# A change to a kernel

A Trainium2 kernel in raw Bass. Each change is traced through the code before it is run; then its result is given, and at the end why.

## The inputs

From the reference program:

~~~python
D_MODEL = 1024
BATCH = 1
SEQ = 512
DEPTH = 1
DEC_BATCH = 8
DEC_SEQ = 1
PAST_LEN = 2048
PAGE_SIZE = 128
NSA_HEADS = 8
NSA_KV_HEADS = 2
NSA_HD = 64
NSA_GROUP = NSA_HEADS // NSA_KV_HEADS
NSA_SCALE = NSA_HD ** -0.5
CMP_BLOCK = 32
CMP_STRIDE = 16
CMP_HID = 128
SEL_BLOCK = 64
SEL_TOP = 16
WINDOW = 512
SEL_Q_BLOCK = 64
WIN_Q_BLOCK = 128
FORCE_SCORE = 1e9
GDN_HEADS = 4
GDN_DK = 128
GDN_DV = 128
CONV_W = 4
GDN_CHUNK = 64
MEM_TOKENS = 256
MEM_HEADS = 4
MEM_HD = 128
MEM_SCALE = MEM_HD ** -0.5
D_FF = 4 * D_MODEL
ROPE_THETA = 10000.0
EPS = 1e-6
Q_NSA = NSA_HEADS * NSA_HD
KV_NSA = NSA_KV_HEADS * NSA_HD
GDN_QK = GDN_HEADS * GDN_DK
GDN_V = GDN_HEADS * GDN_DV
CONV_DIM = 2 * GDN_QK + GDN_V
MEM_Q = MEM_HEADS * MEM_HD
N_BRANCH = 3
IN_SPLITS = (Q_NSA, 6 * KV_NSA, 3 * NSA_HEADS, CONV_DIM, GDN_HEADS, GDN_HEADS, GDN_V, MEM_Q, N_BRANCH * D_MODEL)
IN_DIM = sum(IN_SPLITS)
kernel_name = 'hybrid_nsa_gdn_memory_decoder_step'
~~~

The reference program's inputs, by name, type and shape:

~~~text
x_prompt: float32 [1, 512, 1024]
x_sample: float32 [8, 1, 1024]
cache_cmp_kv: float32 [160, 128, 2, 2, 64]
cache_sel_kv: float32 [160, 128, 2, 2, 64]
cache_win_kv: float32 [8, 512, 2, 2, 64]
state_gdn: float32 [8, 4, 128, 128]
state_gdn_conv: float32 [8, 3, 1536]
cache_mem_kv: float32 [8, 256, 2, 4, 128]
page_table: int32 [8, 16]
mem_prompt: float32 [1, 256, 1024]
g_mix: float32 [1024]
w_in: float32 [1024, 6944]
nsa_q_norm: float32 [64]
nsa_k_norm: float32 [3, 64]
cmp_pe: float32 [2, 32, 64]
cmp_w1: float32 [2, 2048, 128]
cmp_w2: float32 [2, 128, 64]
gdn_conv_w: float32 [4, 1536]
gdn_A_log: float32 [4]
gdn_dt_bias: float32 [4]
gdn_o_norm: float32 [128]
g_mem: float32 [1024]
w_mem_kv: float32 [1024, 1024]
mem_q_norm: float32 [128]
mem_k_norm: float32 [128]
w_br_nsa: float32 [512, 1024]
w_br_gdn: float32 [512, 1024]
w_br_mem: float32 [512, 1024]
w_out: float32 [1024, 1024]
g_ffn: float32 [1024]
w_ff1: float32 [1024, 4096]
w_ff2: float32 [4096, 1024]
~~~

## The kernel

This version passes the check below. Parts that the changes do not touch are left out, as marked.

~~~python
from contextlib import ExitStack
import numpy as np
import concourse.bass as bass
from concourse import mybir
F32 = mybir.dt.float32
I32 = mybir.dt.int32
F32R = mybir.dt.float32r
ALU = mybir.AluOpType
ACT = mybir.ActivationFunctionType
AX = mybir.AxisListType.X
P = 128
DM = 1024
SEQ = 512
NB = 8
NT = SEQ + NB
TT = SEQ // P
HALF = NT // 2
WCOLS = 256
WM = WCOLS // P
# ... lines 20 to 23 left out
NH, NG, HD = 8, 2, 64
HPG = NH // NG
CB, CS = 32, 16
NCMP = PAST // CS - 1
PCMP = SEQ // CS - 1
NSEL = PAST // 64 + 1
WIN = 512
GH, GD = 4, 128
MT, MH, MD = 256, 4, 128
CONV = 3 * GH * GD
CC = CONV // P
DFF = 4 * DM
# ... lines 36 to 38 left out
C_Q, C_KV, C_GN, C_GDN, C_B, C_A, C_Z, C_QM, C_GB, C_END = (
# ... lines 40 to 43 left out
def tok_col(c):
    return c if c < C_GDN else c - (C_B - C_GDN)
def rows(t):
    return P if t < TT else NB
def shape_constants():
# ... lines 49 to 64 left out
    half = HD // 2
# ... lines 66 to 72 left out
    same = (r[:, None] // 32 == r[None, :] // 32) & (h[:, None] // HPG == h[None, :] // HPG) & (h[:, None] < NH) & (h[None, :] < NH)
# ... lines 74 to 80 left out
    return np.concatenate([np.asarray(v, np.float32) for v in parts.values()], 1), at
class Count:
    def __init__(self, sem):
        self.sem, self.n = sem, 0
    def inc(self, ins, k=1):
        ins.then_inc(self.sem, k)
        self.n += k
        return self.n
class Chain(Count):
    def __init__(self, sem, eng):
        super().__init__(sem)
        self.eng = eng
    def step(self, ins):
        self.inc(ins)
        self.eng.wait_ge(self.sem, self.n)
class Steps:
    def __init__(self, sem, names):
        self.sem, self.names, self.n = sem, names, 0
    def done(self, ins, name, t):
        assert self.names[self.n % len(self.names)] == name and self.n // len(self.names) == t, (name, t, self.n)
        ins.then_inc(self.sem, 1)
        self.n += 1
# ... lines 103 to 108 stand in the diff
        self.stack = ExitStack()
        self.const_dram, self.const_at = CONST
    def sb(self, name, shape):
        n, at = -(-int(np.prod(shape[1:])) // 8) * 8, 0
        for a, b in sorted(self.taken.values()):
            if at + n <= a:
                break
            at = max(at, b)
        assert at + n <= self.words and name not in self.taken, (name, at, n, self.taken)
        self.taken[name] = (at, at + n)
        return self.view(name, shape, F32)
    def view(self, name, shape, dtype):
        self.tensors += 1
        t = self.nc.alloc_sbuf_tensor_at(f"{name}_{self.tensors}", shape, dtype, offset=self.base + 4 * self.taken[name][0])
        return t[tuple(slice(0, n) for n in shape)]
    def sbr(self, name, shape):
        if name not in self.taken:
            self.sb(name, shape)
        return self.view(name, shape, F32R)
    def free(self, *names):
        for n in names:
# ... lines 130 to 135 stand in the diff
            if k == name:
                return self.vecs[:, c:c + n]
            c += n
    def C(self, name, a=None, b=None):
        off, n = self.const_at[name]
        a, b = a or 0, n if b is None else b
        return self.consts[:, off + a:off + b]
    def build(self):
        nc = self.nc
        with self.stack:
            self.base = -(-nc.sbuf_base // 32) * 32
# ... lines 147 to 152 stand in the diff
            self.w_loaded = [self.sem(f"w_loaded{i}") for i in range(2)]
            self.w_high, self.w_split = self.sem("w_high"), self.sem("w_split")
            self.x_split = Count(self.sem("x_split"))
            self.issued, self.splits, self.loaded_at = 0, 0, []
            self.acc = self.sem("acc")
            self.units = 0
            self.tile_end = []
            self.tiles = 0
            self.vecs = self.sb("vecs", [P, sum(n for _, n in VECS)])
            self.vecs_loaded = self.sem("vecs_loaded")
# ... lines 163 to 168 stand in the diff
        self.wh = [self.sbr(f"wh{i}", [P, KC, WCOLS]) for i in range(2)]
        self.wl = [self.sbr(f"wl{i}", [P, KC, WCOLS]) for i in range(2)]
    def weight_free(self):
        self.free(*(f"{n}{i}" for n in ("wt", "wh", "wl") for i in range(2)))
    def load_tile(self, sp, srcs, chunks=KC):
# ... lines 174 to 180 left out
        self.loaded_at.append((self.loaded_at[n - 2] if n >= 2 else 0) + 16 * len(srcs))
        self.issued += 1
    def high_low(self, dve, x, high, low, high_sem, high_count):
        dve.tensor_copy(high, x).then_inc(high_sem, 1)
        dve.wait_ge(high_sem, high_count)
        return dve.tensor_tensor(low, x, high.bitcast(F32), ALU.subtract)
# ... lines 187 to 201 left out
        ins = self.high_low(dve, x, high, low, self.x_split.sem, self.x_split.n)
# ... lines 203 to 210 left out
        self.w1 = self.sb("w1", [P, 2, CB // 2, P])
        self.w2 = self.sb("w2", [P, 2, HD])
    def stage_compress(self):
        nc, I, ps = self.nc, self.I, self.ps
        self.hbias = self.sb("hbias", [P, 2])
# ... lines 216 to 218 left out
        self.vc = self.sb("vc", [P, NB, P])
        NCH, J, NP = PAGE // CS, CS // 2, NB * PAGES
# ... lines 221 to 223 left out
        XT = [self.sb(f"XT{i}", [P, 2, J, NG, NP]) for i in range(4)]
        HK = [self.sb(f"HK{i}", [P, NG, NP]) for i in range(2)]
        HV = self.sb("HV", [P, NG, NB, NCH, PAGES])
        S = self.sem
        vec_loaded, const_loaded, w1_loaded, pt_loaded = S("vec_loaded"), S("const_loaded"), S("w1_loaded"), S("pt_loaded")
        chunk_in = [S("chunk_in0"), S("chunk_in1")]
        turned, kept = S("k_turned"), [S("k_kept0"), S("k_kept1")]
        gains_turned, gains, bias_sum, bias = S("gains_turned"), S("gains_kept"), S("bias_sum"), S("bias")
# ... lines 232 to 237 left out
        with nc.Block() as block:
            @block.sync
            def _(sp):
                sp.dma_start(pt[:, :], I["page_table"].rearrange("a (b x) -> (a b) x", x=1)).then_inc(pt_loaded, 16)
                sp.dma_start(self.consts[:, :], self.const_dram).then_inc(const_loaded, 16)
                for n in range(2):
                    self.load_tile(sp, [I["w_mem_kv"][:, WCOLS * n:WCOLS * n + WCOLS]])
            @block.gpsimd
            def _(pool):
                pool.wait_ge(numbered, 1)
                for c in range(NCH):
                    if c >= 2:
                        pool.wait_ge(turned, BANKS * (c - 1))
                    pool.indirect_dma_start(
                        out=raw[c % 2].rearrange("p t v n -> p (t v n)"), out_offset=None, in_=rows_of[:, :],
                        in_offset=bass.IndirectOffsetOnAxis(ap=at8[:, :], axis=0), element_offset=c * CS * 2 * P).then_inc(chunk_in[c % 2], 16)
# ... lines 254 to 329 left out
            def _(act):
# ... lines 331 to 350 left out
                for c in range(NCH):
                    for v in range(2):
# ... lines 353 to 358 left out
                        dst = HV[:, :, :, c, :] if v else HK[c % 2].rearrange("p g (b q) -> p g b q", b=NB)
                        act.activation(dst, ps[:, 4 + v, 0:NG * NP].rearrange("p (g b q) -> p g b q", g=NG, b=NB), ACT.Gelu_apprx_tanh,
                                       bias=self.hbias[:, v:v + 1]).then_inc(gelu, 1)
# ... lines 362 to 384 left out
        nc, I, ps = self.nc, self.I, self.ps
# ... lines 386 to 397 left out
            def _(sp):
                sp.dma_start(x_tok[:, 0:TT, :], I["x_prompt"][0].rearrange("(t p) d -> p t d", p=P)).then_inc(x_loaded[0], 16)
                sp.dma_start(x_tok[0:NB, TT, :], I["x_sample"][:, 0, :]).then_inc(x_loaded[1], 16)
                sp.dma_start(mem_tok[:, :, :], I["mem_prompt"][0].rearrange("(t p) d -> p t d", p=P)).then_inc(x_loaded[2], 16)
            @block.scalar
            def _(act):
                self.norm_act(act, srcs, {0: (x_loaded[0], 16), 4: (x_loaded[1], 16), 5: (x_loaded[2], 16)})
            @block.tensor
            def _(pe):
                self.norm_pe(pe, srcs)
            @block.vector
            def _(dve):
                self.norm_dve(dve, srcs, [[x[:, :, t * P:t * P + rows(t)] for x in (self.uH, self.uL)] for t in range(TT + 1)]
                              + [[x[:, :, t * P:(t + 1) * P] for x in (self.memH, self.memL)] for t in range(2)])
# ... lines 412 to 421 left out
        for i, (src, R, _, _) in enumerate(srcs):
# ... lines 423 to 432 left out
        n, ps = self.n, self.ps
# ... lines 434 to 455 left out
        n, ps = self.n, self.ps
        for i, (_, R, _, _) in enumerate(srcs):
# ... lines 458 to 466 left out
    def dense(self, tag, tiles, units, loads, before=None):
        nc, ps = self.nc, self.ps
        acc, u0, kept = self.acc, self.units, [self.sem(tag + "_kept0"), self.sem(tag + "_kept1")]
# ... lines 470 to 474 left out
            def _(sp):
                for srcs in loads:
                    self.load_tile(sp, srcs)
# ... lines 478 to 490 left out
            def _(act):
                for u, (_, _, _, R, N, dst) in enumerate(units):
                    if u % 2 == 0:
                        act.wait_ge(acc, u0 + u + 1)
                        act.copy(dst, ps[0:R, u % 4, 0:N]).then_inc(kept[0], 1)
# ... lines 496 to 510 left out
        I = self.I
        self.mem_kv = self.sb("mem_kv", [P, 2, 2 * MH * MD])
        self.proj = self.sb("proj", [P, TT + 1, TOKCOLS])
        units = []
# ... lines 515 to 538 left out
        self.dense("proj", tiles, units, tiles[2:])
        self.free("memT", "memH")
        self.weight_free()
    def stage_qk(self):
        nc, I, O, ps, proj = self.nc, self.I, self.O, self.ps, self.proj
        NK = 3 * NG
        self.qT = self.sb("qT", [P, 4, NT])
        self.kT = self.sb("kT", [P, 2 * NG, NT])
        self.qmT = self.sb("qmT", [P, MH, NT])
        self.kmT = self.sb("kmT", [P, MH, MT])
# ... lines 549 to 557 left out
        squared, summed, roots, chain = self.sem("c_squared"), self.sem("c_summed"), self.sem("c_roots"), self.sem("c_chain")
        turned, kept, stored, moved, zeroed = (self.sem("c_" + x) for x in ("turned", "kept", "stored", "moved", "zeroed"))
# ... lines 560 to 567 left out
        with nc.Block() as block:
            @block.gpsimd
            def _(pool):
                pool.memset(self.qblk[:, :, :], 0.0).then_inc(zeroed, 1)
                pool.memset(self.qmpad[:, :, :, :], 0.0).then_inc(zeroed, 1)
                pool.memset(qbd[:, :, :], 0.0).then_inc(zeroed, 1)
                pool.tensor_tensor(self.uT[:, :, :], self.uL.bitcast(F32), self.uH.bitcast(F32), ALU.add).then_inc(joined, 1)
                pool.wait_ge(joined, 1)
            @block.vector
            def _(dve):
                ch = Chain(chain, dve)
                ch.step(dve.memset(ss[:, :, :], 1.0))
                for i in range(TT + 3):
                    dve.wait_ge(squared, 3 * (i + 1) if i <= TT else 3 * (TT + 1) + i - TT)
                    R = rows(i) if i <= TT else P
# ... lines 583 to 603 left out
                for t in range(TT + 1):
                    R, H = rows(t), HD // 2
# ... lines 606 to 632 left out
            ident, banks = self.C("ident"), []
            for t in range(2):
                banks.append(([self.mem_kv[:, t, h * P:(h + 1) * P] for h in range(4)], P, self.kmT[:, :, t * P:(t + 1) * P], ready["mem", t]))
            for t in range(TT + 1):
                R = rows(t)
# ... lines 638 to 658 left out
            def _(act):
                for i in range(TT + 3):
# ... lines 661 to 665 left out
                    if i <= TT:
                        R = rows(i)
# ... lines 668 to 688 left out
                act.wait_ge(kept, NBK)
                act.copy(self.qmpad.rearrange("p b h c -> p b (h c)")[:, :, 0:P:33], self.qmT[:, :, SEQ:NT].rearrange("p h b -> p b h")).then_inc(kept, 1)
            @block.sync
            def _(sp):
                for v in range(2):
                    for h in range(2):
                        sp.dma_start(self.w1[:, v, 8 * h:8 * h + 8, :], I["cmp_w1"].rearrange("v (m p) f -> v p m f", p=P)[v, :, 8 * h:8 * h + 8]).then_inc(w_loaded, 16)
                sp.dma_start(self.w2[:, :, :], I["cmp_w2"].rearrange("v f d -> f v d")).then_inc(w_loaded, 16)
                for i in range(2):
                    sp.dma_start(self.vnew[:, i], proj[0:NB, TT, C_KV + 256 * (i + 1) + P:C_KV + 256 * (i + 2)]).then_inc(moved, 16)
                sp.dma_start(O["s_win"][:, 0:WIN - 1], I["cache_win_kv"][:, 1:WIN]).then_inc(stored, 16)
                sp.wait_ge(chain, ready["mem", 1])
                sp.dma_start(O["p_mem"][0].rearrange("(t p) v h d -> p t (v h d)", p=P), self.mem_kv[:, :, :]).then_inc(stored, 16)
                sp.wait_ge(chain, ready[TT])
                for i, name in enumerate(("cmp", "sel", "win")):
                    c = C_KV + 256 * i
                    sp.dma_start(O["p_" + name][0].rearrange("(t p) v g d -> p t (v g d)", p=P), proj[:, 0:TT, c:c + 256]).then_inc(stored, 16)
                    sp.dma_start(O["s_" + name][:, WIN - 1 if name == "win" else 0].rearrange("b v g d -> b (v g d)"), proj[0:NB, TT, c:c + 256]).then_inc(stored, 16)
                sp.wait_ge(stored, 16 * 8)
                sp.wait_ge(moved, 32)
        self.free("sq", "ropetmp", "qbd", "ssq", "uH")
    def stage_prompt_attention(self):
        assert SEQ // 64 <= 16 and SEQ <= WIN
        nc, I, ps, proj = self.nc, self.I, self.ps, self.proj
        self.pt = self.sb("pt", [1, NB * PAGES]).bitcast(I32)
        self.slots = {j: self.sb(f"slot{j}", [P, PAGES * 256]) for j in (0, 2)}
        self.pt_loaded, self.filled = self.sem("e_pt"), [self.sem(f"e_slot{j}") for j in range(4)]
        XT, HT = self.sb("XT", [P, 4, SEQ // 2]), self.sb("HT", [P, 2, 2, PCMP])
        kc = self.sb("kcp", [P, NG, 32])
        vc = self.sb("vcp", [32, P])
# ... lines 719 to 752 stand in the diff
                sp.dma_start(self.pt[:, :], I["page_table"].rearrange("(a b) p -> a (b p)", a=1)).then_inc(self.pt_loaded, 16)
                sp.wait_ge(self.pt_loaded, 16)
                for j in (0, 2):
                    self.load_pages(sp, j, j)
            @block.gpsimd
# ... lines 758 to 829 stand in the diff
                        scores(u + 1)
                    if u < NU:
# ... lines 832 to 876 stand in the diff
                        bank = ps[g * HD:(g + 1) * HD, q, :].rearrange("p (c v t e) -> p c v t e", c=2, v=2, e=2)
                        for e in range(2):
# ... lines 879 to 933 stand in the diff
        with eng.Fori(0, PAGES) as p:
            page = eng.value_load(self.pt[0:1, bass.ds(p + b * PAGES, 1)], min_val=0, max_val=pool_kv.shape[0] - 1)
            eng.dma_start(dst[:, bass.ds(p, 1)], pool_kv[bass.ds(page, 1)].rearrange("a r c -> r a c")).then_inc(self.filled[j], 16)
    def stage_sample_attention(self):
        nc, I, O, ps, proj = self.nc, self.I, self.O, self.ps, self.proj
        ident = self.C("ident")
# ... lines 940 to 942 left out
        KT = [self.sb(f"KT{i}", [P, PAST]) for i in range(2)]
# ... lines 944 to 946 left out
        pc, PTc = self.sb("pc", [P, NCMP]), self.sb("PTc", [P, P])
        imp = self.sb("imp", [P, 4, NSEL])
        bias = self.sb("bias", [P, R4, NSEL])
# ... lines 950 to 956 left out
        NTL = {"sel": PAGES, "win": WIN // P, "mem": MT // P}
# ... lines 958 to 960 left out
        for br, _ in jobs:
            base.append(base[-1] + 4 * KU[br] + PU[br])
        loads = []
        at = [0] * 4
        for br, _ in jobs:
            at = [a + 16 * (PAGES if br == "sel" else 1) for a in at]
            loads.append(list(at))
        S = self.sem
        filled, slot_free = self.filled, S("e_slot_free")
        e_s, e_max, e_exp, e_pt, e_ptk, e_imp, e_o, chain = (S("e1_" + x) for x in ("s", "max", "exp", "pt", "ptk", "imp", "o", "chain"))
        turned, kept, s_done, s_read, nmax, p_ready, o_ready, o_read = (S("e_turned"), [S("e_kept0"), S("e_kept1")], S("e_scores"), S("e_sread"),
# ... lines 972 to 987 left out
        with nc.Block() as block:
# ... lines 989 to 1004 left out
            def _(pool):
                for n in range(len(jobs)):
                    for j in (1, 3):
                        load(pool, n, j)
            @block.tensor
            def _(pe):
# ... lines 1011 to 1030 left out
                for n, (br, r) in enumerate(jobs):
                    T = NTL[br]
# ... lines 1033 to 1079 left out
            def keep_keys(eng, copy, k, n):
                br, r = jobs[n]
                u = base[n]
                for j in range(4):
                    for i in range(KU[br]):
                        if u % 2 == k:
# ... lines 1086 to 1089 left out
                            if br == "mem":
                                dst = KT[j % 2][:, 0:MH * MT].rearrange("p (h t) -> p h t", h=MH)[:, :, i * P:(i + 1) * P]
                                src = src.rearrange("p (h t) -> p h t", h=MH)
                            else:
                                dst = KT[j % 2][:, i * 512:(i + 1) * 512]
# ... lines 1095 to 1194 left out
        I = self.I
# ... lines 1196 to 1199 left out
        tiles, units = [], []
# ... lines 1201 to 1208 left out
        nc, I, O, ps, proj, graw = self.nc, self.I, self.O, self.ps, self.proj, self.graw
        ident = self.C("ident")
# ... lines 1211 to 1216 left out
        S = self.sem
        buf_in, turned, kept, convd, silu, gates, gact, stored, zeroed = (S("f_" + x) for x in ("buf", "turned", "kept", "conv", "silu", "g", "gact", "stored", "zero"))
        chain = S("f_chain")
# ... lines 1220 to 1223 left out
            def _(sp):
                sp.dma_start(buf[:, :], I["state_gdn_conv"].rearrange("b j c -> (b j) c")).then_inc(buf_in, 16)
                sp.dma_start(O["s_conv"][:, 0:2], I["state_gdn_conv"][:, 1:3]).then_inc(stored, 16)
                sp.wait_ge(kept, 6)
                sp.dma_start(O["p_conv"][0], newc[0:3, :]).then_inc(stored, 16)
                sp.dma_start(O["s_conv"][:, 2], newc[3:3 + NB, :]).then_inc(stored, 16)
                sp.wait_ge(stored, 48)
# ... lines 1231 to 1311 left out
        nc, I, O, ps, proj = self.nc, self.I, self.O, self.ps, self.proj
        ident, cT = self.C("ident"), self.cT
# ... lines 1314 to 1317 left out
        X, XT = [B["X0"], B["X1"]], [B["XT0"], B["XT1"]]
        sc = self.sb("g_sc", [P, 12, GH])
        DEC, DL, LAST, ED, EDL, EL, RQ, RK, RQE, RKB, RKBE, RKD = range(12)
        so = self.sb("g_so", [P, GH])
        S = self.sem
        L = 7
# ... lines 1324 to 1329 left out
        bank = lambda b: ps[:, b, :].rearrange("p (h d) -> p h d", h=GH)
# ... lines 1331 to 1334 left out
            def _(sp):
                v.wait(sp, "state", TT - 1)
                sp.dma_start(O["p_state"][0].rearrange("h k v -> k h v"), B["state"][:, :, :]).then_inc(stored, 16)
                sp.wait_ge(stored, 16)
# ... lines 1339 to 1436 left out
                    v.done(dve.tensor_tensor(sc[:, DL, :], sc[:, LAST, :], sc[:, DEC, :], ALU.subtract), "sc", t)
# ... lines 1438 to 1501 left out
        nc, I, O, ps, proj = self.nc, self.I, self.O, self.ps, self.proj
        ident, cT = self.C("ident"), self.cT
# ... lines 1504 to 1508 left out
        pairs = self.sb("s_pairs", [P, HB, 2])
# ... lines 1510 to 1518 left out
        S = self.sem
# ... lines 1520 to 1526 left out
            def _(sp):
                for h in range(GH):
                    sp.dma_start(S0[:, h], I["state_gdn"][:, h].rearrange("b k v -> k b v")).then_inc(s_in, 16)
                for srcs, chunks in self.merge_tiles()[0:2]:
                    self.load_tile(sp, srcs, chunks)
                for h in range(GH):
                    v.wait(sp, f"add{2 * h + 1}", 0)
                    sp.dma_start(O["s_state"][:, h].rearrange("b k v -> k b v"), S0[:, h]).then_inc(stored, 16)
                sp.wait_ge(stored, 64)
# ... lines 1536 to 1590 left out
                v.done(dve.tensor_copy(pairs[:, :, 1], qkn[:, 0:HB]), "pairs", 0)
# ... lines 1592 to 1625 left out
        I, tiles = self.I, []
        for br, w in enumerate((I["w_br_nsa"], I["w_br_gdn"], I["w_br_mem"])):
# ... lines 1628 to 1636 left out
        nc, ps, proj = self.nc, self.ps, self.proj
        ident = self.C("ident")
        self.oH, self.oL = oH, oL = self.sbr("oH", [P, 3, 4, NT]), self.sbr("oL", [P, 3, 4, NT])
        turned, oH_kept, oL_kept = (self.sem("t_" + x) for x in ("turned", "oH_kept", "oL_kept"))
# ... lines 1641 to 1644 left out
            def _(pe):
                for i in range(NO):
                    br, t = i // (TT + 1), i % (TT + 1)
                    if i >= 8:
                        pe.wait_ge(oL_kept, i - 7)
                    for c in range(4):
                        ins = pe.transpose(ps[:, i % 8, c * P:c * P + rows(t)], proj[0:rows(t), t, cols[br] + c * P:cols[br] + (c + 1) * P],
                                           ident[0:rows(t), 0:rows(t)])
                    ins.then_inc(turned, 1)
            @block.vector
            def _(dve):
                for i in range(NO):
                    br, t = i // (TT + 1), i % (TT + 1)
                    dve.wait_ge(turned, i + 1)
                    cut = lambda x: x[:, br, :, t * P:t * P + rows(t)]
                    src = ps[:, i % 8, :].rearrange("p (c t) -> p c t", c=4)[:, :, 0:rows(t)]
                    self.high_low(dve, src, cut(oH), cut(oL), oH_kept, i + 1).then_inc(oL_kept, 1)
                dve.wait_ge(oL_kept, NO)
        self.free("proj")
    def stage_merge(self):
        nc, ps, oH, oL = self.nc, self.ps, self.oH, self.oL
# ... lines 1666 to 1670 left out
        S = self.sem
# ... lines 1672 to 1674 left out
        NU, PAIRS = len(U), len(tiles) // 2
# ... lines 1676 to 1682 left out
            def _(sp):
                for srcs, chunks in tiles[2:]:
                    self.load_tile(sp, srcs, chunks)
                for srcs in self.out_tiles()[0:2]:
                    self.load_tile(sp, srcs)
# ... lines 1688 to 1704 left out
            def _(act):
                for q in range(PAIRS):
                    for i, (m, tok) in enumerate(U):
                        u = q * NU + i
                        act.wait_ge(acc, u0 + 2 * q * NU + i + 1)
                        if q:
                            act.wait_ge(taken, u - NU + 1)
                        act.activation(sig[:, m, tok], ps[:, u % 4, 0:HALF], ACT.Sigmoid).then_inc(gated, 1)
# ... lines 1713 to 1741 left out
        nc, I, ps = self.nc, self.I, self.ps
# ... lines 1743 to 1756 left out
            def _(sp):
                sp.dma_start(h[:, 0:TT, :], I["x_prompt"][0].rearrange("(t p) d -> p t d", p=P)).then_inc(x_in, 16)
                sp.dma_start(h[0:NB, TT, :], I["x_sample"][:, 0, :]).then_inc(x_in_sample, 16)
                for srcs in tiles[2:]:
                    self.load_tile(sp, srcs)
                for n in range(2):
                    self.load_tile(sp, [I["w_ff1"][:, WCOLS * n:WCOLS * (n + 1)]])
# ... lines 1764 to 1775 left out
            def _(act):
                self.norm_act(act, srcs, {t: (h_ready, UN * (len(tiles) - 1) + t + 1) for t in range(UN)})
# ... lines 1778 to 1794 left out
        nc, I, O, ps, h = self.nc, self.I, self.O, self.ps, self.h
# ... lines 1796 to 1798 left out
        relu, squared, high, low, summed, copied, turned, added, stored, zeroed = (
            self.sem("ff_" + x) for x in ("relu", "squared", "high", "low", "summed", "copied", "turned", "added", "stored", "zeroed"))
        acc, u0, first = self.acc, self.units, self.tiles
        U, QUARTERS, HT = self.tile_units(), DFF // DM, DM // WCOLS
        NU, QT = len(U), 2 * HT
# ... lines 1804 to 1861 left out
            def _(act):
                with act.Fori(0, QUARTERS) as q:
                    for k in range(QU):
                        act.wait_ge(acc, q * (2 * QU) + (u0 + k + 1))
                        act.activation(positive[:, k % 4, :], ps[:, k % 4, 0:HALF], ACT.Relu).then_inc(relu, 1)
# ... lines 1867 to 1919 left out
    arrays, ins = {}, {}
# ... lines 1921 to 1924 left out
        ins[name] = nc.dram_tensor("in_" + name, a.shape, mybir.dt.from_np(a.dtype), kind="ExternalInput").ap()
# ... lines 1926 to 1931 left out
~~~

## The check

Each version is built for the chip and then run in the instruction-level simulator with its race detector on. The run must end, and the outputs must be finite and agree with the reference within bounds. A version can fail by a data race, a semaphore race, a deadlock, NaN or inf, wrong values, a read of memory that it has not written, or a refusal by the build. The simulator fills memory that was never written with NaN and refuses most reads of bytes that still belong to an earlier tile.

## Change 1, to the kernel above

~~~diff
--- before.py
+++ after.py
@@ -103,6 +103,14 @@
     def wait(self, eng, name, t):
         if t >= 0:
             eng.wait_ge(self.sem, t * len(self.names) + self.names.index(name) + 1)
+def by_key(*programs):
+    live = [[next(x), n, x] for n, x in enumerate(programs)]
+    while live:
+        low = min(live, key=lambda x: x[:2])
+        try:
+            low[0] = next(low[2])
+        except StopIteration:
+            live.remove(low)
 class Kernel:
     def __init__(self, nc, I, O, CONST):
         self.nc, self.I, self.O = nc, I, O
@@ -130,6 +138,15 @@
             del self.taken[n]
     def sem(self, name):
         return self.stack.enter_context(self.nc.semaphore(name))
+    def retire(self):
+        if self.local:
+            self.nc.clear_and_free_semaphores(self.local)
+            self.nc.all_engine_barrier()
+            self.local = []
+    def local_sem(self, name):
+        s = self.nc.alloc_semaphore(name=name)
+        self.local.append(s)
+        return s
     def V(self, name):
         c = 0
         for k, n in VECS:
@@ -147,6 +164,7 @@
             self.words = (nc.sbuf_usable_end - self.base) // 4
             self.tensors = 0
             self.taken = {}
+            self.local = []
             self.ps = self.stack.enter_context(nc.psum_tensor("ps", [P, 8, 512], F32))
             self.consts = self.sb("consts", [P, sum(n for _, n in self.const_at.values())])
             self.gcol = self.sb("gcol", [P, 104])
@@ -163,6 +181,7 @@
             stages = self.stages()
             for s in stages:
                 s()
+                self.retire()
     def weight_setup(self):
         if "wt0" not in self.taken:
             self.wt = [self.sb(f"wt{i}", [P, KC, WCOLS]) for i in range(2)]
@@ -719,34 +738,28 @@
         self.gate = self.sb("gate", [P, TT + 1, 3 * NH])
         sc, cs = self.sb("sc", [P, NH, 32]), self.sb("cs", [P, 2, NH])
         PTc = self.sb("PTc", [32, NH, P])
-        Pb, PTb = [self.sb(f"Pb{i}", [P, SEQ]) for i in range(2)], [self.sb(f"PTb{i}", [P, SEQ]) for i in range(2)]
-        nm, rs, rg = self.sb("nm", [P, 2]), self.sb("rs", [P, 4]), self.sb("rg", [P, 2])
-        S = self.sem
+        Pm, PTm = self.sb("Pm", [P, 2, MT]), self.sb("PTm", [P, 2, MT])
+        mm, ms, mr = self.sb("mm", [P, 2]), self.sb("ms", [P, 4]), self.sb("mr", [P, 2])
+        Pb = [self.sb(f"Pb{i}", [P, 2, SEQ]) for i in range(2)]
+        PTb = self.view("w1", [P, 2, 2, SEQ], F32)
+        PTb = [PTb[:, i] for i in range(2)]
+        nm, rs, rg = self.sb("nm", [P, 2, 2]), self.sb("rs", [P, 4, 2]), self.sb("rg", [P, 2, 2])
+        S = self.local_sem
         w_loaded = self.w1_loaded
         turned, kept, gelu, small_ready, small_kept = (S("d_" + x) for x in ("turned", "kept", "gelu", "small", "smallkept"))
         gates, zeroed = S("d_gates"), S("d_zeroed")
-        c_s, c_max, c_exp, c_p, c_t, c_tk, c_o, c_chain = (S("dc_" + x) for x in ("s", "max", "exp", "p", "t", "tk", "o", "chain"))
+        c_s, c_max, c_exp, c_p, c_t, c_tk, c_o, c_done, c_chain = (S("dc_" + x) for x in ("s", "max", "exp", "p", "t", "tk", "o", "done", "chain"))
+        m_s, m_max, m_p, m_t, m_tk, m_o, m_done, m_chain = (S("dm_" + x) for x in ("s", "max", "exp", "turned", "kept", "out", "done", "chain"))
         s_ready, nmax, p_ready, pt_ready, pt_kept, o_ready, o_done, v_chain = (S("u_" + x) for x in (
             "scores", "max", "exp", "turned", "kept", "out", "done", "chain"))
         hid0 = 2 * NB
         ident = self.C("ident")
-        units = []
-        for qt in range(TT):
-            q = slice(qt * P, (qt + 1) * P)
-            for h in range(NH):
-                g, lo = h // HPG, h % 2 * HD
-                for br in range(2):
-                    vcol = C_KV + 256 * (br + 1) + P + g * HD
-                    units.append(dict(
-                        q=self.qT[lo:lo + HD, h // 2, q], k=self.kT[lo:lo + HD, br * NG + g, 0:(qt + 1) * P], n=qt + 1, causal=True,
-                        v=[proj[:, t, vcol:vcol + HD] for t in range(qt + 1)], N=HD, gate=self.gate[:, qt, 3 * h + 1 + br:3 * h + 2 + br],
-                        dst=proj[:, qt, h * HD:(h + 1) * HD]))
-            for h in range(MH):
-                c = tok_col(C_QM) + h * MD
-                units.append(dict(q=self.qmT[:, h, q], k=self.kmT[:, h, :], n=MT // P, causal=False,
-                                  v=[self.mem_kv[:, t, MH * MD + h * MD:MH * MD + (h + 1) * MD] for t in range(MT // P)], N=MD, gate=None,
-                                  dst=proj[:, qt, c:c + MD]))
-        NU = len(units)
+        query = lambda qt: slice(qt * P, (qt + 1) * P)
+        pairs = [(qt, h) for qt in range(TT) for h in range(NH)]
+        mems = [(qt, h) for qt in range(TT) for h in range(MH)]
+        NU, NM, MB = len(pairs), len(mems), MT // P
+        cmp_key = lambda qt, k: 6 + 2 * qt + k / 4
+        mem_key = lambda u: u + 0.1
         with nc.Block() as block:
             @block.sync
             def _(sp):
@@ -758,72 +771,112 @@
             def _(pool):
                 pool.memset(kc[:, :, :], 0.0).then_inc(zeroed, 1)
                 pool.memset(vc[:, :], 0.0).then_inc(zeroed, 1)
-            @block.tensor
-            def _(pe):
+            def cmp_pe(pe):
+                yield 0
                 for q in range(2):
                     for c in range(4):
                         a = C_KV + c % 2 * P
                         ins = pe.transpose(ps[:, q, c * P:(c + 1) * P], proj[:, 2 * q + c // 2, a:a + P], ident)
                     ins.then_inc(turned, 1)
+                yield 2
                 pe.wait_ge(w_loaded, 80)
                 pe.wait_ge(kept, 4)
                 for v in range(2):
                     for m in range(CB // 2):
-                        ins = pe.matmul(ps[:, 4 + v, 0:2 * PCMP], self.w1[:, v, m, :], XT[:, 2 * v:2 * v + 2, m:m + 8 * (PCMP - 1) + 1:8],
+                        ins = pe.matmul(ps[:, 5 + v, 0:2 * PCMP], self.w1[:, v, m, :], XT[:, 2 * v:2 * v + 2, m:m + 8 * (PCMP - 1) + 1:8],
                                         start=(m == 0), stop=(m == CB // 2 - 1))
                     ins.then_inc(self.hid_ready, 1)
+                yield 4
                 pe.wait_ge(gelu, 2)
                 for g in range(NG):
                     for half in range(2):
-                        pe.matmul(ps[half * HD:half * HD + HD, 3, g * 32:g * 32 + PCMP], self.w2[:, 0, :], HT[:, 0, g, :], start=True, stop=True)
+                        pe.matmul(ps[half * HD:half * HD + HD, 7, g * 32:g * 32 + PCMP], self.w2[:, 0, :], HT[:, 0, g, :], start=True, stop=True)
                 for g in range(NG):
-                    ins = pe.matmul(ps[0:PCMP, 2, g * HD:(g + 1) * HD], HT[:, 1, g, :], self.w2[:, 1, :], start=True, stop=True)
+                    ins = pe.matmul(ps[0:PCMP, 1, g * HD:(g + 1) * HD], HT[:, 1, g, :], self.w2[:, 1, :], start=True, stop=True)
                 ins.then_inc(small_ready, 1)
-                pe.wait_ge(small_kept, 2)
                 for qt in range(TT):
-                    if qt:
+                    yield cmp_key(qt, 0)
+                    if qt == 0:
+                        pe.wait_ge(small_kept, 2)
+                    else:
                         pe.wait_ge(c_p, qt)
                     for h in range(NH):
                         lo = h % 2 * HD
-                        ins = pe.matmul(ps[:, 5 + h % 2, h // 2 * 32:(h // 2 + 1) * 32], self.qT[lo:lo + HD, h // 2, qt * P:(qt + 1) * P],
+                        ins = pe.matmul(ps[:, 5 + h % 2, h // 2 * 32:(h // 2 + 1) * 32], self.qT[lo:lo + HD, h // 2, query(qt)],
                                         kc[lo:lo + HD, h // HPG, :], start=True, stop=True)
                     ins.then_inc(c_s, 1)
+                    yield cmp_key(qt, 4)
                     pe.wait_ge(c_p, qt + 1)
+                    if qt:
+                        pe.wait_ge(c_tk, 2 * qt)
                     for h in range(NH):
-                        if h == 0 and qt:
-                            pe.wait_ge(c_tk, 2 * qt)
                         ins = pe.transpose(ps[0:32, h // HPG, h % HPG * P:(h % HPG + 1) * P], sc[:, h % 2 * HPG + h // 2, :], ident)
                         if h % HPG == HPG - 1:
                             ins.then_inc(c_t, 1)
+                    yield cmp_key(qt, 7)
                     pe.wait_ge(c_tk, 2 * qt + 2)
                     if qt:
-                        pe.wait_ge(o_done, qt)
+                        pe.wait_ge(c_done, qt)
                     for h in range(NH):
                         g = h // HPG
                         ins = pe.matmul(ps[:, 7, h * HD:(h + 1) * HD], PTc[:, h, :], vc[:, g * HD:(g + 1) * HD], start=True, stop=True)
                     ins.then_inc(c_o, 1)
-                pe.wait_ge(o_done, TT)
+            def mem_pe(pe):
+                for u in range(NM + 2):
+                    yield mem_key(u)
+                    if u < NM:
+                        qt, h = mems[u]
+                        if u >= 3:
+                            pe.wait_ge(m_done, u - 2)
+                        pe.matmul(ps[:, 2 + u % 3, 0:MT], self.qmT[:, h, query(qt)], self.kmT[:, h, :], start=True, stop=True).then_inc(m_s, 1)
+                    if 1 <= u <= NM:
+                        w = u - 1
+                        pe.wait_ge(m_p, w + 1)
+                        for c in range(MB):
+                            ins = pe.transpose(ps[:, 2 + w % 3, MT + c * P:MT + (c + 1) * P], Pm[:, w % 2, c * P:(c + 1) * P], ident)
+                        ins.then_inc(m_t, 1)
+                    if u >= 2:
+                        w = u - 2
+                        h = mems[w][1]
+                        pe.wait_ge(m_tk, w + 1)
+                        for c in range(MB):
+                            ins = pe.matmul(ps[:, 2 + w % 3, 0:P], PTm[:, w % 2, c * P:(c + 1) * P],
+                                            self.mem_kv[:, c, MH * MD + h * MD:MH * MD + (h + 1) * MD], start=(c == 0), stop=(c == MB - 1))
+                        ins.then_inc(m_o, 1)
+            @block.tensor
+            def _(pe):
+                by_key(cmp_pe(pe), mem_pe(pe))
                 def scores(u):
-                    x = units[u]
+                    qt, h = pairs[u]
+                    g, lo, L = h // HPG, h % 2 * HD, (qt + 1) * P
                     if u >= 2:
-                        pe.wait_ge(p_ready, u - 1)
-                    pe.matmul(ps[:, u % 2, 0:x["n"] * P], x["q"], x["k"], start=True, stop=True).then_inc(s_ready, 1)
+                        pe.wait_ge(p_ready, 2 * (u - 1))
+                    for br in range(2):
+                        ins = pe.matmul(ps[:, 2 * (u % 2) + br, 0:L], self.qT[lo:lo + HD, h // 2, query(qt)], self.kT[lo:lo + HD, br * NG + g, 0:L],
+                                        start=True, stop=True)
+                    ins.then_inc(s_ready, 1)
                 def turn(u):
-                    x = units[u]
-                    pe.wait_ge(p_ready, u + 1)
+                    for br in range(2):
+                        pe.wait_ge(p_ready, 2 * u + br + 1)
+                        if u:
+                            pe.wait_ge(pt_kept, 2 * (u - 1) + br + 1)
+                        for c in range(pairs[u][0] + 1):
+                            ins = pe.transpose(ps[:, 4 + br, c * P:(c + 1) * P], Pb[u % 2][:, br, c * P:(c + 1) * P], ident)
+                        ins.then_inc(pt_ready, 1)
+                def values(u):
+                    qt, h = pairs[u]
+                    g = h // HPG
                     if u >= 2:
-                        pe.wait_ge(pt_kept, u - 1)
-                    for c in range(x["n"]):
-                        ins = pe.transpose(ps[:, 2 + u % 2, c * P:(c + 1) * P], Pb[u % 2][:, c * P:(c + 1) * P], ident)
-                    ins.then_inc(pt_ready, 1)
-                def values(u):
-                    x = units[u]
-                    pe.wait_ge(pt_kept, u + 1)
-                    if u >= 2:
-                        pe.wait_ge(o_done, TT + u - 1)
-                    for c in range(x["n"]):
-                        ins = pe.matmul(ps[:, 4 + u % 2, 0:x["N"]], PTb[u % 2][:, c * P:(c + 1) * P], x["v"][c], start=(c == 0), stop=(c == x["n"] - 1))
+                        pe.wait_ge(o_done, 2 * (u - 1))
+                    for br in range(2):
+                        pe.wait_ge(pt_kept, 2 * u + br + 1)
+                        vcol = C_KV + 256 * (br + 1) + P + g * HD
+                        for c in range(qt + 1):
+                            ins = pe.matmul(ps[:, 6 + u % 2, br * HD:(br + 1) * HD], PTb[u % 2][:, br, c * P:(c + 1) * P],
+                                            proj[:, c, vcol:vcol + HD], start=(c == 0), stop=(c == qt))
                     ins.then_inc(o_ready, 1)
+                pe.wait_ge(c_done, TT)
+                pe.wait_ge(m_done, NM)
                 scores(0)
                 for u in range(NU + 1):
                     if u + 1 < NU:
@@ -832,45 +885,69 @@
                         turn(u)
                     if u:
                         values(u - 1)
-            @block.scalar
-            def _(act):
+            def cmp_act(act):
+                yield 0
                 for t in range(TT + 1):
                     act.activation(self.gate[0:rows(t), t, :], proj[0:rows(t), t, C_GN:C_GN + 24], ACT.Sigmoid).then_inc(gates, 1)
+                yield 2
                 for v in range(2):
                     act.wait_ge(self.hid_ready, hid0 + v + 1)
-                    act.activation(HT[:, v, :, :], ps[:, 4 + v, 0:2 * PCMP].rearrange("p (g n) -> p g n", g=2),
+                    act.activation(HT[:, v, :, :], ps[:, 5 + v, 0:2 * PCMP].rearrange("p (g n) -> p g n", g=2),
                                    ACT.Gelu_apprx_tanh, bias=self.hbias[:, v:v + 1]).then_inc(gelu, 1)
                 for qt in range(TT):
+                    yield cmp_key(qt, 0)
                     act.wait_ge(c_max, qt + 1)
                     act.activation(sc[:, :, :], sc[:, :, :], ACT.Exp).then_inc(c_exp, 1)
+                    yield cmp_key(qt, 4)
                     for i in range(2):
                         act.wait_ge(c_t, 2 * qt + i + 1)
                         if qt:
                             act.wait_ge(c_o, qt)
                         act.copy(PTc[:, HPG * i:HPG * i + HPG, :], ps[0:32, i, :].rearrange("p (h t) -> p h t", h=HPG)).then_inc(c_tk, 1)
+            def mem_act(act):
+                for u in range(NM + 1):
+                    yield mem_key(u)
+                    if u < NM:
+                        act.wait_ge(m_max, u + 1)
+                        if u >= 2:
+                            act.wait_ge(m_t, u - 1)
+                        if u >= 4:
+                            act.wait_ge(m_done, u - 3)
+                        act.activation(Pm[:, u % 2, :], ps[:, 2 + u % 3, 0:MT], ACT.Exp, bias=mm[:, u % 2:u % 2 + 1],
+                                       accum_out=ms[:, u % 4:u % 4 + 1]).then_inc(m_p, 1)
+                    if u:
+                        w = u - 1
+                        act.wait_ge(m_t, w + 1)
+                        if w >= 2:
+                            act.wait_ge(m_o, w - 1)
+                        act.copy(PTm[:, w % 2, :], ps[:, 2 + w % 3, MT:2 * MT]).then_inc(m_tk, 1)
+            @block.scalar
+            def _(act):
+                by_key(cmp_act(act), mem_act(act))
                 def exp(u):
-                    x = units[u]
-                    L = x["n"] * P
+                    L = (pairs[u][0] + 1) * P
                     act.wait_ge(nmax, u + 1)
-                    if u >= 2:
-                        act.wait_ge(pt_ready, u - 1)
                     if u >= 4:
-                        act.wait_ge(o_done, TT + u - 3)
-                    act.activation(Pb[u % 2][:, 0:L], ps[:, u % 2, 0:L], ACT.Exp, bias=nm[:, u % 2:u % 2 + 1],
-                                   accum_out=rs[:, u % 4:u % 4 + 1]).then_inc(p_ready, 1)
+                        act.wait_ge(o_done, 2 * (u - 3))
+                    for br in range(2):
+                        if u >= 2:
+                            act.wait_ge(pt_ready, 2 * (u - 2) + br + 1)
+                        act.activation(Pb[u % 2][:, br, 0:L], ps[:, 2 * (u % 2) + br, 0:L], ACT.Exp, bias=nm[:, u % 2, br:br + 1],
+                                       accum_out=rs[:, u % 4, br:br + 1]).then_inc(p_ready, 1)
                 def keep(u):
-                    L = units[u]["n"] * P
-                    act.wait_ge(pt_ready, u + 1)
+                    L = (pairs[u][0] + 1) * P
                     if u >= 2:
                         act.wait_ge(o_ready, u - 1)
-                    act.copy(PTb[u % 2][:, 0:L], ps[:, 2 + u % 2, 0:L]).then_inc(pt_kept, 1)
+                    for br in range(2):
+                        act.wait_ge(pt_ready, 2 * u + br + 1)
+                        act.copy(PTb[u % 2][:, br, 0:L], ps[:, 4 + br, 0:L]).then_inc(pt_kept, 1)
                 for u in range(NU + 1):
                     if u < NU:
                         exp(u)
                     if u:
                         keep(u - 1)
-            @block.vector
-            def _(dve):
+            def cmp_dve(dve):
+                yield 0
                 for q in range(2):
                     dve.wait_ge(turned, q + 1)
                     for g in range(NG):
@@ -879,55 +956,74 @@
                             dst = XT.rearrange("p (v g) t -> p v g t", v=2)[e * HD:(e + 1) * HD, :, g, q * P:(q + 1) * P]
                             ins = dve.tensor_copy(dst.rearrange("p v (c t) -> p c v t", c=2), bank[:, :, :, :, e])
                         ins.then_inc(kept, 1)
+                yield 4
                 dve.wait_ge(small_ready, 1)
                 dve.wait_ge(zeroed, 2)
-                dve.tensor_copy(kc[:, :, 0:PCMP], ps[:, 3, 0:64].rearrange("p (g n) -> p g n", g=2)[:, :, 0:PCMP]).then_inc(small_kept, 1)
-                dve.tensor_copy(vc[0:PCMP, :], ps[0:PCMP, 2, 0:P]).then_inc(small_kept, 1)
+                dve.tensor_copy(kc[:, :, 0:PCMP], ps[:, 7, 0:64].rearrange("p (g n) -> p g n", g=2)[:, :, 0:PCMP]).then_inc(small_kept, 1)
+                dve.tensor_copy(vc[0:PCMP, :], ps[0:PCMP, 1, 0:P]).then_inc(small_kept, 1)
                 dve.wait_ge(gates, TT + 1)
                 ch = Chain(c_chain, dve)
                 over = lambda a: a.unsqueeze(1).broadcast_to([P, NH, 32])
                 each = lambda a: a.unsqueeze(2).broadcast_to([P, NH, 32])
                 for qt in range(TT):
+                    yield cmp_key(qt, 0)
                     dve.wait_ge(c_s, qt + 1)
                     ch.step(dve.tensor_tensor(sc.rearrange("p (e h) n -> p e h n", e=2), ps[:, 5:7, 0:HPG * 32].rearrange("p e (h n) -> p e h n", h=HPG),
                                               self.C("cmpbias", 32 * qt, 32 * qt + 32).unsqueeze(1).unsqueeze(1).broadcast_to([P, 2, HPG, 32]), ALU.add))
                     ch.step(dve.tensor_reduce(cs[:, 0, :], sc[:, :, :], AX, ALU.max))
                     dve.tensor_tensor(sc[:, :, :], sc[:, :, :], each(cs[:, 0, :]), ALU.subtract).then_inc(c_max, 1)
+                    yield cmp_key(qt, 2)
                     dve.wait_ge(c_exp, qt + 1)
                     ch.step(dve.tensor_reduce(cs[:, 1, :], sc[:, :, :], AX, ALU.add))
                     ch.step(dve.reciprocal(cs[:, 1, :], cs[:, 1, :]))
                     ch.step(dve.tensor_tensor(sc[:, :, :], sc[:, :, :], each(cs[:, 1, :]), ALU.mult))
                     dve.tensor_tensor(sc[:, :, :], sc[:, :, :], over(self.C("cmpok", 32 * qt, 32 * qt + 32)), ALU.mult).then_inc(c_p, 1)
+                    yield cmp_key(qt, 7)
                     dve.wait_ge(c_o, qt + 1)
                     g0 = self.gate[:, qt, 0:3 * NH:3].unsqueeze(2).broadcast_to([P, NH, HD])
-                    dve.tensor_tensor(proj[:, qt, 0:NH * HD].rearrange("p (h d) -> p h d", d=HD), ps[:, 7, :].rearrange("p (h d) -> p h d", d=HD), g0, ALU.mult).then_inc(o_done, 1)
-                dve.wait_ge(o_done, TT)
+                    dve.tensor_tensor(proj[:, qt, 0:NH * HD].rearrange("p (h d) -> p h d", d=HD), ps[:, 7, :].rearrange("p (h d) -> p h d", d=HD), g0, ALU.mult).then_inc(c_done, 1)
+            def mem_dve(dve):
+                ch = Chain(m_chain, dve)
+                for u in range(NM + 2):
+                    yield mem_key(u)
+                    if u < NM:
+                        dve.wait_ge(m_s, u + 1)
+                        dve.tensor_reduce(mm[:, u % 2:u % 2 + 1], ps[:, 2 + u % 3, 0:MT], AX, ALU.max, negate=True).then_inc(m_max, 1)
+                    if u >= 2:
+                        w = u - 2
+                        qt, h = mems[w]
+                        c = tok_col(C_QM) + h * MD
+                        dve.wait_ge(m_o, w + 1)
+                        ch.step(dve.reciprocal(mr[:, w % 2:w % 2 + 1], ms[:, w % 4:w % 4 + 1]))
+                        dve.tensor_scalar(proj[:, qt, c:c + MD], ps[:, 2 + w % 3, 0:P], mr[:, w % 2:w % 2 + 1], None, ALU.mult).then_inc(m_done, 1)
+            @block.vector
+            def _(dve):
+                by_key(cmp_dve(dve), mem_dve(dve))
+                dve.wait_ge(c_done, TT)
                 vch = Chain(v_chain, dve)
                 def biggest(u):
-                    x = units[u]
-                    L = x["n"] * P
+                    L = (pairs[u][0] + 1) * P
                     dve.wait_ge(s_ready, u + 1)
-                    if x["causal"]:
-                        vch.step(dve.tensor_tensor(ps[:, u % 2, L - P:L], ps[:, u % 2, L - P:L], self.C("causal"), ALU.add))
-                    dve.tensor_reduce(nm[:, u % 2:u % 2 + 1], ps[:, u % 2, 0:L], AX, ALU.max, negate=True).then_inc(nmax, 1)
+                    s = ps[:, 2 * (u % 2):2 * (u % 2) + 2, :]
+                    vch.step(dve.tensor_tensor(s[:, :, L - P:L], s[:, :, L - P:L], self.C("causal").unsqueeze(1).broadcast_to([P, 2, P]), ALU.add))
+                    dve.tensor_reduce(nm[:, u % 2, :], s[:, :, 0:L], AX, ALU.max, negate=True).then_inc(nmax, 1)
                 def finish(u):
-                    x = units[u]
-                    out, r = ps[:, 4 + u % 2, 0:x["N"]], rg[:, u % 2:u % 2 + 1]
+                    qt, h = pairs[u]
+                    dst, r = proj[:, qt, h * HD:(h + 1) * HD], rg[:, u % 2, :]
                     dve.wait_ge(o_ready, u + 1)
-                    vch.step(dve.reciprocal(r, rs[:, u % 4:u % 4 + 1]))
-                    if x["gate"] is None:
-                        dve.tensor_scalar(x["dst"], out, r, None, ALU.mult).then_inc(o_done, 1)
-                    else:
-                        vch.step(dve.tensor_tensor(r, r, x["gate"], ALU.mult))
-                        dve.wait_ge(o_done, TT + u)
-                        dve.scalar_tensor_tensor(x["dst"], out, r, x["dst"], ALU.mult, ALU.add).then_inc(o_done, 1)
+                    vch.step(dve.reciprocal(r, rs[:, u % 4, :]))
+                    vch.step(dve.tensor_tensor(r, r, self.gate[:, qt, 3 * h + 1:3 * h + 3], ALU.mult))
+                    for br in range(2):
+                        if br:
+                            dve.wait_ge(o_done, 2 * u + 1)
+                        dve.scalar_tensor_tensor(dst, ps[:, 6 + u % 2, br * HD:(br + 1) * HD], r[:, br:br + 1], dst, ALU.mult, ALU.add).then_inc(o_done, 1)
                 for u in range(NU + 2):
                     if u < NU:
                         biggest(u)
                     if u >= 2:
                         finish(u - 2)
-        self.free("w1", "w2", "hbias", "XT", "HT", "kcp", "vcp", "sc", "cs", "PTc", "Pb0", "Pb1", "PTb0", "PTb1", "nm", "rs", "rg",
-                  "qT", "kT", "qmT", "kmT", "mem_kv")
+        self.free("w1", "w2", "hbias", "XT", "HT", "kcp", "vcp", "sc", "cs", "PTc", "Pm", "PTm", "mm", "ms", "mr", "Pb0", "Pb1",
+                  "nm", "rs", "rg", "qT", "kT", "qmT", "kmT", "mem_kv")
     def load_pages(self, eng, b, j):
         pool_kv = self.I["cache_sel_kv"].rearrange("n r v g d -> n r (v g d)")
         dst = self.slots[j].rearrange("p (t c) -> p t c", t=PAGES)
~~~

### Trace

1. Diff, in order.
   - `by_key` is added: a build-time merge of generators by (key, index).
   - `retire`, `local_sem` and `self.local` are added; `retire()` runs after each stage.
   - Prompt attention buffers: new `Pm`, `PTm` [P,2,256], `mm`, `ms`, `mr`; `Pb` becomes 2 x [P,2,512]; `PTb` becomes a view over `w1`; `nm`, `rs`, `rg` gain a branch axis.
   - Semaphores come from `local_sem`; `c_done` and the `dm_` family are new.
   - `units` is replaced by `pairs` (32) and `mems` (16).
   - PE: compression uses banks 0, 1, 5, 6, 7; memory attention uses 2, 3, 4; the pair phase uses 0-3 for scores, 4-5 for transposes and 6-7 for values.
   - ACT and DVE are split the same way, and the free list is changed.

2. `by_key`. `live = [[next(x), n, x] ...]` runs each generator to its first yield, which emits no engine instruction. Each later `next` emits one segment. PE order is cmp 0, mem 0, mem 1, cmp 2, mem 2, mem 3, cmp 4, and so on. Numeric keys and `n` decide the minimum, so generators are never compared. Sound.

3. Can the merged orders deadlock? PE segments wait only on lower keys:
   - key 2 on `kept` (0), key 4 on `gelu` (2), key 6 on `small_kept` (4);
   - key 7 on `c_p` (6.5), key 7.75 on `c_tk` (7);
   - `c_p, qt` at 6+2qt on 4.5+2qt.

   Memory PE at u waits for `m_done >= u-2`, which is unit u-3, finished by DVE at key u-1. It also waits for `m_p` of u-1 and `m_tk` of u-2, both ACT key u-1. At equal key DVE waits only on PE (`turned`, `small_ready`, `c_s`, `c_o`, `m_s`, `m_o`), and ACT on PE or DVE (`hid_ready`, `c_t`, `m_max`, `m_t`, `c_max`). The relation PE, DVE, ACT has no cycle. Last trip u=17: PE does values(15), DVE finishes 15, `m_done` reaches 16 = NM. Closed.

4. Compression banks. The bank 0 and 1 transposes are drained before `pe.wait_ge(kept, 4)` (2 q x 2 g). Hidden sums go to 5 and 6, read by gelu; `gelu, 2` precedes any rewrite. Small results go to bank 7 and bank 1 (`ps[0:PCMP, 1, ...]`), and `small_kept, 2` comes before the qt=0 scores. The qt=0 transposes into bank 1 and values into bank 7 therefore follow both DVE reads. For qt=1, `c_p,1`, `c_tk,2` and `c_done,1` guard 5/6, 0/1 and 7.

5. Memory banks. Unit u owns bank 2+u%3: scores in columns 0:256, transposes in 256:512, values in 0:128. The accesses form one chain: m_s, DVE max, m_max, ACT exp, m_p, PE transpose, m_t, ACT copy, m_tk, PE values, m_o, DVE, m_done. Unit 3 reuses bank 2 after `m_done, 1`. No two engines meet in one bank, and the value group's start clears no open group.

6. Memory SBUF reuse.
   - `Pm[u%2]` waits for `m_t, u-1`, unit u-2.
   - `PTm[w%2]` waits for `m_o, w-1`, unit w-2.
   - `ms[u%4]` waits for `m_done, u-3`, unit u-4.
   - `mm[u%2]` has no explicit wait. Does DVE overwrite it while exp(u-2) reads it? DVE first waits for `m_s, u+1`. PE issued that score after segment u-1, which waited for `m_p, u-1`. That closes it transitively.

7. DVE read-after-write. The Trainium skill on VectorE says the pipeline drain does not make a same-engine read safe. `mr` passes through `ch.step` before use. In the compression, `c_exp` and `c_o` waits stand after the two unchained writes of `sc`. `c_chain` and `m_chain` are separate semaphores with separate counters, so interleaving cannot fill another chain's count.

8. Pair handover. PE waits for `c_done, 4` and `m_done, 16` before scores(0), freeing banks 0-4 and 7; banks 5 and 6 were read before `c_p`. DVE waits for `c_done, TT` before adding onto `proj`.

9. Pair trips.
   - scores(2): `p_ready, 2` means both branches of unit 0 are done; banks 0 and 1 are free, and DVE's read preceded `nmax`.
   - turn(1), br 0: `pt_kept, 1` frees bank 4. br 1: `pt_kept, 2` frees bank 5.
   - exp(4): `o_done, 2` is unit 0, freeing `rs[0]`; `pt_ready, 5` and `6` are unit 2, freeing `Pb[0]`.
   - keep(2): `o_ready, 1` frees `PTb[0]`.
   - values(2): `o_done, 2` frees bank 6.
   - finish(u), br 1: `o_done, 2u+1` follows br 0 of that unit, so the destination read is fresh.
   - Last: values(31) waits for `o_done, 60`, unit 29.

   Progress: scores(u) sits in PE trip u-1, exp(u) and keep(u-1) in ACT trip u, finish(u-2) in DVE trip u. Each waits on something already reachable.

10. Accumulation in bank 6/7. Branch 0 completes all chunks before branch 1's start. The Trainium skill on PSUM says the start clears bits, not data, so columns 0:64 survive. Row tiles: even h uses partitions 0-63 with banks 0/1, odd h uses 64-127 with 2/3, so two row tiles never share a bank. Compression keeps the same split by `5 + h % 2`.

11. `PTb` over `w1`. `w1` holds 2 x 16 x 128 = 4096 words and the view takes 2048. The first ACT write is in keep(0). ACT has by then passed `hid_ready` for both v, after the last matmul that reads `w1`, and PE had waited for `w_loaded, 80`. `w1` is freed only at the end, so no other name gets these bytes.

12. Operands. `s` is [P,2,512] in two PSUM banks. The add has one PSUM input and one SBUF input, broadcast to [P,2,P], with fp32 output. The reduction gives [P,2] into `nm[:, u % 2, :]`. Gate columns 3h+1:3h+3 equal the former 3h+1+br. Bias and accumulator slices are [P,1]. Legal.

13. Space. Old: 2048 + 24 words. New: 512 + 512 + 24 + 2048 + 24 = 3120 words. Growth is 1048 words, 4192 bytes. TOKCOLS and several persistent shapes are left out, so no total can be formed.

14. `retire`. Local semaphores receive only engine increments here; `pt_loaded`, `filled` and `w1_loaded` stay outside. The final `o_done` increment (64) has no waiter, so is the clear ordered after it? That depends on the block's exit, whose code is not printed. An `all_engine_barrier` follows the clear, which protects later users. This one stays partly open, together with space.

15. Weighing. No printed line gives a race, a cycle, a wrong count or an unwritten read. The riskiest new access is `PTb` over `w1`, closed by `act.wait_ge(self.hid_ready, hid0 + v + 1)`. Residual doubt lies in the clear against the last `o_done` increment and in the 4192 added bytes. The forecast is a pass.

Verdict before the run: it passes the check (chance of passing: 80 in 100).

### Result

The version passed the check.

## Why change 1 passed

A near version failed with a data race:

~~~text
PsumBankConflict: PSUM bank conflict (core 0): PE WRITE(ps) and the earlier Activation READ(ps) both use PSUM bank 2, partitions 0-31, and nothing orders them: the earlier instruction is Activation instruction #259 and engine PE is only synchronized with Activation instructions through #257.
Prior Instruction I-4775 : ACT TensorCopy wait:S[dm_turned]>=1 out=[dt.float32@PTm_73_3729_set:[[512, 128], [1, 256]]] in=[dt.float32@ps_set+1280:[[4096, 128], [1, 256]]]  update:S[dm_kept]++1
[cut]
~~~

From that version to this one (the hunks that bear on the fault; 2 others are left out):

~~~diff
--- before.py
+++ after.py
@@ -827,14 +827,12 @@
                     if u < NM:
                         qt, h = mems[u]
-                        if u >= 2:
-                            pe.wait_ge(m_p, u - 1)
-                        pe.matmul(ps[:, 2 + u % 2, 0:MT], self.qmT[:, h, query(qt)], self.kmT[:, h, :], start=True, stop=True).then_inc(m_s, 1)
+                        if u >= 3:
+                            pe.wait_ge(m_done, u - 2)
+                        pe.matmul(ps[:, 2 + u % 3, 0:MT], self.qmT[:, h, query(qt)], self.kmT[:, h, :], start=True, stop=True).then_inc(m_s, 1)
                     if 1 <= u <= NM:
                         w = u - 1
                         pe.wait_ge(m_p, w + 1)
-                        if w >= 2:
-                            pe.wait_ge(m_tk, w - 1)
                         for c in range(MB):
-                            ins = pe.transpose(ps[:, 2 + w % 2, MT + c * P:MT + (c + 1) * P], Pm[:, w % 2, c * P:(c + 1) * P], ident)
+                            ins = pe.transpose(ps[:, 2 + w % 3, MT + c * P:MT + (c + 1) * P], Pm[:, w % 2, c * P:(c + 1) * P], ident)
                         ins.then_inc(m_t, 1)
                     if u >= 2:
@@ -842,8 +840,6 @@
                         h = mems[w][1]
                         pe.wait_ge(m_tk, w + 1)
-                        if w >= 4:
-                            pe.wait_ge(m_done, w - 3)
                         for c in range(MB):
-                            ins = pe.matmul(ps[:, 4, w % 4 * P:(w % 4 + 1) * P], PTm[:, w % 2, c * P:(c + 1) * P],
+                            ins = pe.matmul(ps[:, 2 + w % 3, 0:P], PTm[:, w % 2, c * P:(c + 1) * P],
                                             self.mem_kv[:, c, MH * MD + h * MD:MH * MD + (h + 1) * MD], start=(c == 0), stop=(c == MB - 1))
                         ins.then_inc(m_o, 1)
@@ -918,5 +914,5 @@
                         if u >= 4:
                             act.wait_ge(m_done, u - 3)
-                        act.activation(Pm[:, u % 2, :], ps[:, 2 + u % 2, 0:MT], ACT.Exp, bias=mm[:, u % 2:u % 2 + 1],
+                        act.activation(Pm[:, u % 2, :], ps[:, 2 + u % 3, 0:MT], ACT.Exp, bias=mm[:, u % 2:u % 2 + 1],
                                        accum_out=ms[:, u % 4:u % 4 + 1]).then_inc(m_p, 1)
                     if u:
@@ -925,5 +921,5 @@
                         if w >= 2:
                             act.wait_ge(m_o, w - 1)
-                        act.copy(PTm[:, w % 2, :], ps[:, 2 + w % 2, MT:2 * MT]).then_inc(m_tk, 1)
+                        act.copy(PTm[:, w % 2, :], ps[:, 2 + w % 3, MT:2 * MT]).then_inc(m_tk, 1)
             @block.scalar
             def _(act):
@@ -993,5 +989,5 @@
                     if u < NM:
                         dve.wait_ge(m_s, u + 1)
-                        dve.tensor_reduce(mm[:, u % 2:u % 2 + 1], ps[:, 2 + u % 2, 0:MT], AX, ALU.max, negate=True).then_inc(m_max, 1)
+                        dve.tensor_reduce(mm[:, u % 2:u % 2 + 1], ps[:, 2 + u % 3, 0:MT], AX, ALU.max, negate=True).then_inc(m_max, 1)
                     if u >= 2:
                         w = u - 2
@@ -1000,5 +996,5 @@
                         dve.wait_ge(m_o, w + 1)
                         ch.step(dve.reciprocal(mr[:, w % 2:w % 2 + 1], ms[:, w % 4:w % 4 + 1]))
-                        dve.tensor_scalar(proj[:, qt, c:c + MD], ps[:, 4, w % 4 * P:(w % 4 + 1) * P], mr[:, w % 2:w % 2 + 1], None, ALU.mult).then_inc(m_done, 1)
+                        dve.tensor_scalar(proj[:, qt, c:c + MD], ps[:, 2 + w % 3, 0:P], mr[:, w % 2:w % 2 + 1], None, ALU.mult).then_inc(m_done, 1)
             @block.vector
             def _(dve):
~~~

The likeliest place to break was bank reuse in memory attention, where PE, ACT and DVE all use one bank per unit. Unit u owns bank `2 + u % 3`, and PE rewrites it only after `pe.wait_ge(m_done, u - 2)`. Unit 3 returns to bank 2 after `m_done` reaches 1. That increment follows unit 0's max, exp, transpose copy and final DVE read, because each waits on the one before.

The near version used `2 + u % 2` and waited only for `pe.wait_ge(m_p, u - 1)`. Its message names the ACT copy that waits for `dm_turned` >= 1 and reads `ps_set+1280`: 1280 = 2 x 512 + 256, so this is unit 0's copy from bank 2, columns 256 up. The PE write is likely the unit 2 score matmul. It needed only unit 0's exp (likely #257), while the copy is #259. The columns are disjoint, yet the bank is shared.

The deciding rule is on the Trainium skill's PSUM page: two engines on one bank and 32-partition quadrant collide whatever the columns, so accesses must be ordered by bank. The message applies the same rule. In this version values also go to the unit's own bank, after `m_tk`, so one `m_done` wait covers every use. No chip run is shown.

The trace in hindsight. The forecast was right. Step 5 decided it: it follows one chain per bank and recounts correctly, with unit 3 held by `m_done, 1`. Step 3 shows that this stronger wait makes no cycle. The last step names `PTb` over `w1` as the riskiest access. That overlay is closed by the `hid_ready` waits, but the near version broke at the bank reuse that step 5 had closed. Steps 13 and 14 left two doubts resting on unprinted code: the added 4192 bytes, and the semaphore clear against the last `o_done` increment. The pass settles the added bytes at the build, and the clear for the simulator but not for a chip.

To carry over. When an attention pipeline is regrouped so that scores, transposes and values share PSUM banks, list every engine's last access to each bank and check that the rewrite waits for all of them, or for the latest one where they form one chain, even where the columns are disjoint.
